# A change to a kernel

A Trainium2 kernel in Tile for eight cores. Each change is traced through the code before it is run; then its result is given, and at the end why.

## The inputs

From the reference program:

~~~python
D_MODEL = 1024
BATCH = 1
SEQ = 256
DEPTH = 2
D_MIX = D_MODEL
CONV_CH = D_MIX // 2
SGU_CH = D_MIX - CONV_CH
CONV_GROUPS = 8
SGU_HEADS = 4
SGU_HEAD_DIM = SGU_CH // SGU_HEADS
CONV_WIDTH = 31
CHUNK = 128
D_IN = 2 * CONV_CH + 2 * SGU_CH
D_FF = 2816
N_EXPERTS = 8
TOP_K = 2
N_DENSE = (DEPTH + 1) // 2
N_MOE = DEPTH // 2
EPS = 1e-6
DEPTH_2 = 1
N_META = 16
BLOCK = 128
PAD = BLOCK - N_META
HEAD_DIM = 64
SB_HEADS = 8
SB_WIDTH = SB_HEADS * HEAD_DIM
SWA_Q_HEADS = 16
SWA_KV_HEADS = 2
SWA_GROUP = SWA_Q_HEADS // SWA_KV_HEADS
SWA_WIDTH = SWA_Q_HEADS * HEAD_DIM
SWA_KV_WIDTH = SWA_KV_HEADS * HEAD_DIM
WINDOW = 128
ROPE_THETA = 10000.0
RMS_EPS = 1e-6
SPLITS = (SB_WIDTH, SB_WIDTH, SB_WIDTH, SWA_WIDTH, SWA_KV_WIDTH, SWA_KV_WIDTH, SB_WIDTH, SWA_WIDTH, D_MODEL, D_MODEL)
IN_COLS = sum(SPLITS)
_drawn_inputs = setup_float32
def setup_float32(seed=0):
    out = dict(first_inputs(seed))
    for name, value in second_inputs(seed + 1).items():
        if name != "x":
            out[name + "_2"] = value
    return out
def setup_float32(seed=0):
    import zlib
    import numpy as np
    out = dict(_drawn_inputs(seed))
    spreads = {}
    factors = {'conv_nb': 3.478,
     'sgu_nb': 3.863,
     'norm_gain_2': 7.977,
     'attn_sinks_2': 8.0,
     'final_norm_gain_2': 2.707}
    for name, (base, spread) in spreads.items():
        noise = np.random.default_rng([zlib.crc32(name.encode()), seed]).standard_normal(out[name].shape)
        drawn = base * np.exp(spread * noise) if base else spread * noise
        out[name] = __import__('jax').numpy.asarray(drawn.astype(out[name].dtype))
    for name, factor in factors.items():
        out[name] = (out[name] * factor).astype(out[name].dtype)
    return out
def setup_inputs():
    return {k: jnp.asarray(v).astype(jnp.bfloat16) for k, v in setup_float32(0).items()}
~~~

## The kernel

This version passes the check below. Parts that the changes do not touch are left out, as marked.

~~~python
import ml_dtypes
import numpy as np
from concourse import mybir
import concourse.bass as bass
BF = mybir.dt.bfloat16
F16 = mybir.dt.float16
F32 = mybir.dt.float32
I32 = mybir.dt.int32
ALU = mybir.AluOpType
AF = mybir.ActivationFunctionType
AX = mybir.AxisListType
EPS = 1e-6
NC8 = ("core_a", "core_b", "hbm")
def input_shard_spec():
    a = NC8
    return {
        "conv_w": (None, None, None, a),
        "conv_b": (None, a),
        "conv_ng": (None, a),
        "conv_nb": (None, a),
        "sgu_ng": (None, a),
        "sgu_nb": (None, a),
# ... lines 23 to 40 left out
def _tables():
    inv = 10000.0 ** (-np.arange(32, dtype=np.float32) / 32)
    pos = np.arange(272, dtype=np.float32)
    ang = inv[:, None] * pos[None, :]
    c, s = np.cos(ang), np.sin(ang)
    cs = np.concatenate([c, c, -s, s], 0)
    i = np.arange(128)
    ident = np.eye(128, dtype=np.float32)
    ustrict = (i[:, None] < i[None, :]).astype(np.float32)
    uincl = (i[:, None] <= i[None, :]).astype(np.float32)
    NEG = -1e30
    sbm = np.where((127 - i)[None, :] >= i[:, None], NEG, 0)
    m = np.arange(16)
    sw0 = np.zeros((128, 144), np.float32)
    sw0[:, :16] = np.where(i[:, None] < 112 + m[None, :], 0, NEG)
    sw0[:, 16:] = np.where(i[None, :] <= i[:, None], 0, NEG)
    sw1 = np.zeros((128, 256), np.float32)
    sw1[:, :128] = np.where(i[None, :] > i[:, None], 0, NEG)
    sw1[:, 128:] = np.where(i[None, :] <= i[:, None], 0, NEG)
    qc = np.concatenate([c, c, c, c], 0)[:, 16:]
    qs = np.concatenate([-s, s, -s, s], 0)[:, 16:]
    swap = ident[:, i ^ 32]
    f32 = np.concatenate([cs, qc, qs], 1).astype(np.float32)
    msk = np.concatenate([sbm, sw0, sw1], 1).astype(ml_dtypes.bfloat16)
    f16 = np.concatenate([ustrict, uincl, swap], 1).astype(np.float16)
    return f32, f16, msk
def kernel(tc, ins, outs):
    nc = tc.nc
    G8 = [list(range(8))]
    V, A, P, T, SY = nc.vector, nc.scalar, nc.gpsimd, nc.tensor, nc.sync
    ET = mybir.EngineType
    tf32, tf16, tmsk = _tables()
    cf32 = nc.inline_tensor(tf32, name="cf32")
    cf16 = nc.inline_tensor(tf16, name="cf16")
    cmsk = nc.inline_tensor(tmsk, name="cmsk")
    from contextlib import ExitStack
    es = ExitStack()
    with es:
        es.enter_context(tc.manual_schedule(engines={ET.SP, ET.Activation, ET.DVE, ET.PE, ET.Pool}))
        cst = es.enter_context(tc.sbuf_pool(name="cst", bufs=1))
        wp = es.enter_context(tc.sbuf_pool(name="wp", bufs=1))
        ap = es.enter_context(tc.sbuf_pool(name="ap", bufs=1))
        tp = es.enter_context(tc.sbuf_pool(name="tp", bufs=3))
        pp = es.enter_context(tc.psum_pool(name="pp", bufs=7))
        pw = es.enter_context(tc.psum_pool(name="pw", bufs=1))
        cnt = [0]
        def psum(shape, dt=F32):
            cnt[0] += 1
            n = 1
            for s in shape[1:]:
                n *= s
            full = pp.tile([128, 512 if dt == F32 else 1024], dt, name=f"ps{cnt[0]}", tag="ps")
            v = full[: shape[0], :n]
            if len(shape) == 3:
                v = v.rearrange("p (a b) -> p a b", a=shape[1])
            return v
        def tmp(shape, dt, tag, bufs=None):
            cnt[0] += 1
            n = 1
            for v_ in shape[1:]:
                n *= v_
            if dt == F32 and 192 <= n <= 280:
                full = tp.tile([128, 280], F32, name=f"{tag}_{cnt[0]}", tag="g", bufs=14)
                v = full[: shape[0], :n]
                return v.rearrange("p (a b) -> p a b", a=shape[1]) if len(shape) == 3 else v
            return tp.tile(list(shape), dt, name=f"{tag}_{cnt[0]}", tag=tag, **({"bufs": bufs} if bufs else {}))
        x_sb = ap.tile([128, 2, 1024], BF, name="x_sb", tag="big4", bufs=1)
        xin = ins["x"][0].rearrange("(s p) f -> p s f", p=128)
        SY.dma_start(out=x_sb[:, 0, :], in_=xin[:, 0, :])
        A.dma_start(out=x_sb[:, 1, :], in_=xin[:, 1, :])
        gmr = cst.tile([8, 128], BF, name="gmr")
        A.dma_start(out=gmr[:], in_=ins["norm_mix"][0].rearrange("(j p) -> j p", j=8))
        pid = SY.partition_id()
        vr = cst.tile([66, 128], BF, name="vr")
        sgw = cst.tile([128, 2, 128], BF, name="sgw")
        c16 = cst.tile([128, 384], F16, name="c16")
        ustr16, uinc16, swap16 = c16[:, 0:128], c16[:, 128:256], c16[:, 256:384]
        sng = cst.tile([128, 2, 64], BF, name="sng")
        snb = cst.tile([128, 2, 64], BF, name="snb")
        cb = cst.tile([1, 2, 64], BF, name="cb")
        sgb = cst.tile([1, 2, 128], BF, name="sgb")
        vr2 = cst.tile([5, 128], BF, name="vr2")
        ones16 = cst.tile([128, 128], F16, name="ones16")
        onesq = cst.tile([128, 128], BF, name="onesq")
        identbf = cst.tile([128, 128], BF, name="identbf")
        Cs = [ap.tile([128, 288], F16, name=f"C{l}") for l in range(2)]
        with tc.manual_schedule(engines={ET.Pool}):
            P.memset(onesq[:], 1.0)
            P.affine_select(out=identbf[:], in_=onesq[:], pattern=[[-1, 128]], base=0, channel_multiplier=1, compare_op=ALU.is_equal, fill=0.0)
            P.dma_start(out=vr[0:62, 0:64], in_=ins["conv_w"].rearrange("l t o c -> (l t o) c"))
            P.dma_start(out=vr[62:64, 0:64], in_=ins["conv_ng"][:, :])
            P.dma_start(out=vr[64:66, 0:64], in_=ins["conv_nb"][:, :])
            P.memset(ones16[:], 1.0)
            for l in range(2):
                P.memset(Cs[l][:, 0:32], 0.0)
# ... lines 136 to 140 left out
        queue, after = [], [None]
        def ld(out, in_):
            i = SY.dma_start(out=out, in_=in_)
            if after[0] is not None:
                tc.add_manual_dep(i.ins, after[0].ins.name, mybir.DependencyInfo(mybir.DependencyClass.Sync, mybir.DependencyReason.DATA), reason="loads wait for the exchange")
                after[0] = None
            return i
        def pump(n, gate=None):
            after[0] = gate
            for _ in range(n):
                if queue:
                    queue.pop(0)()
            after[0] = None
        def load_mixer(l):
            win_v = ins["w_in"][l].rearrange("(j p) f -> p j f", p=128) if l == 0 else ins["w_in"][l].rearrange("(p j) f -> p j f", j=8)
            w = wp.tile([128, 8, 320], BF, name=f"win{l}", tag=f"win{l}")
            for dst, src in (
# ... lines 158 to 165 left out
            o = wp.tile([128, 8, 128], BF, name=f"wout{l}")
# ... lines 167 to 174 left out
        xo = ap.tile([128, 2, 128], BF, name="xo")
# ... lines 176 to 180 left out
        fw = wp.tile([128, 8, 352], BF, name="fwg", tag="shA")
        fu = wp.tile([128, 8, 352], BF, name="fwu", tag="shB")
# ... lines 183 to 185 left out
        fd = wp.tile([128, 3, 1024], BF, name="fwd", tag="shC")
        for k in range(3):
            n = 128 if k < 2 else 96
            queue.append(lambda k=k, n=n: ld(fd[0:n, k, :], ins["ffn_wd"][0, 128 * k : 128 * k + n, :]))
        load_mixer(1)
        rt = cst.tile([128, 8], BF, name="rt")
        CS = cst.tile([128, 272], F32, name="CS")
        iota = cst.tile([128, 256], F16, name="iota")
        qcs = cst.tile([128, 512], F32, name="qcs")
        queue.append(lambda: ld(rt[:], ins["moe_router"][0]))
        mt = cst.tile([16, 1024], BF, name="mt")
        gn2 = cst.tile([128, 8], BF, name="gn2")
        snk = cst.tile([128, 2], BF, name="snk")
        fngb = cst.tile([128, 128], BF, name="fngb")
        msk = cst.tile([128, 528], BF, name="msk")
        sbm, sw0, sw1 = msk[:, 0:128], msk[:, 128:272], msk[:, 272:528]
        def load_expert(c):
            c0 = 256 * c
            w = wp.tile([128, 3, 2048], BF, name=f"mw{cnt[0]}_{c}", tag="mw", bufs=6)
            cnt[0] += 1
            wg = w[:, 0, :].rearrange("p (j f) -> p j f", j=8)
            wu = w[:, 1, :].rearrange("p (j f) -> p j f", j=8)
# ... lines 208 to 211 left out
            for k in range(2):
                queue.append(lambda k=k: ld(wd[:, k, :], ins["moe_wd"][0, 0, c0 + 128 * k : c0 + 128 * k + 128, :]))
            return wg, wu, wd, w
        ring = [load_expert(c) for c in range(6)]
        busy = cst.tile([128, 512], BF, name="busy")
        wps = pw.tile([128, 512], F32, name="wps")
        V.memset(busy[:], 0.0)
        mhalf = cst.tile([128, 4], F32, name="mhalf")
        V.memset(mhalf[:], -0.5)
        facs = cst.tile([128, 4], F32, name="facs")
        for i, c in enumerate((0.125, 0.0625, 0.5, -0.125)):
            V.memset(facs[:, i : i + 1], c)
        mean16 = cst.tile([128, 1], F16, name="mean16")
        V.memset(mean16[:], 1.0 / 1024.0)
        ident16 = cst.tile([128, 128], F16, name="ident16")
        ident32 = cst.tile([128, 128], F32, name="ident32")
        def powh(v, shape):
            y = tmp(shape, F32, "nwy", 6)
            P.tensor_tensor(out=y[:], in0=v, in1=mhalf[: shape[0], : shape[1]], op=ALU.pow)
            return y
        def rsqrt(v, shape, scale=1.0):
            t = tmp(shape, F32, "nwa", 6)
            V.tensor_scalar(out=t[:], in0=v, scalar1=scale, scalar2=EPS, op0=ALU.mult, op1=ALU.add)
            return powh(t[:], shape)
        def bcast_rows(r, dst=None):
            ps = psum([128, 256])
            for s in range(2):
                T.matmul(ps[:, 128 * s : 128 * s + 128], lhsT=r[:, s : s + 1].to_broadcast([128, 128]), rhs=ident32[:], start=True, stop=True)
            rb = tmp([128, 256], F32, "rb") if dst is None else dst
            A.copy(out=rb[:], in_=ps)
            return rb
        def warm(n):
            for _ in range(n):
                T.matmul(wps[:], lhsT=busy[:, 0:128], rhs=busy[:], start=True, stop=True)
        def halves(f):
            r = []
            for s in range(2):
                c = slice(128 * s, 128 * s + 128)
                ps = psum([128, 128])
                f(ps, c)
                r.append((ps, c))
            return r
        turn = [0]
        def opening(outs, stream=None):
            turn[0] += stream is None
            cm = tc.collective(replica_groups=G8, stream=stream or f"s{turn[0] % 2}", shared_outs=outs, sems=len(outs))
            return cm, cm.__enter__()
        def send(pairs, opened=None, stream=None):
            cm, cc = opened or opening([d for d, _, _ in pairs], stream)
            for (d, s_, kw), sem in zip(pairs, cc.sems):
                cc.remote_dma_broadcast_einops(d, s_, remote_sem=sem, **kw)
            for (d, _, _), sem in zip(pairs, cc.sems):
                cc.wait_inc(sem, 16, acquire=[d])
            cm.__exit__(None, None, None)
        def AGP(j):
            return dict(repeat="R (a j) t -> S (R a) j t", sizes=dict(j=j))
        ALLP = dict(repeat="R p c -> S p R c")
        dummy = cst.tile([128, 1], F32, name="dummy")
        def table(f):
            A.activation(out=dummy[:], in_=mhalf[:, 0:1], func=f)
        table(AF.Gelu)
        id2 = cst.tile([128, 64], BF, name="id2")
# ... lines 274 to 277 left out
        junk = ap.tile([128, 1024], BF, name="junk0", tag="xe", bufs=1)
        junk2 = ap.tile([128, 1024], BF, name="junk1", tag="O16", bufs=1)
        warm(4)
        pts = [psum([128, 4, 256], BF), psum([128, 4, 256], BF)]
        pgm = psum([128, 8], BF)
# ... lines 283 to 289 left out
        gm0f = cst.tile([128, 8], F32, name="gm0f")
        V.tensor_copy(gm0f[:], pgm)
        xg = ap.tile([128, 8, 256], F16, name="xg0", tag="xg", bufs=2)
        va = tmp([128, 2], F32, "va", 1)
        for j in (0, 4, 1, 5, 2, 6, 3, 7):
            if j >= 4:
                A.activation(out=xg[:, j, :], in_=pts[j // 4][:, j % 4, :], func=AF.Copy, scale=gm0f[:, j : j + 1])
            else:
                V.tensor_scalar(out=xg[:, j, :], in0=pts[j // 4][:, j % 4, :], scalar1=gm0f[:, j : j + 1], scalar2=None, op0=ALU.mult)
            if j == 0:
                V.tensor_scalar(out=va[:], in0=ss0[:], scalar1=1 / 1024.0, scalar2=EPS, op0=ALU.mult, op1=ALU.add)
# ... lines 301 to 303 left out
        cw2 = cst.tile([128, 2, 16], BF, name="cw2")
        V.memset(cw2[64:128], 0.0)
        vc = cst.tile([128, 66], F32, name="vc")
        cng = [vc[0:64, 62:63], vc[0:64, 63:64]]
        cnb = [vc[0:64, 64:65], vc[0:64, 65:66]]
        Dg = [cst.tile([128, 16, 64], BF, name=f"D{l}") for l in range(2)]
        wsT = [cst.tile([128, 128], F16, name=f"wsT{l}") for l in range(2)]
        def prep_taps():
            V.tensor_copy(vr[:, 64:128], vr[:, 0:64])
            pvr = psum([128, 66], BF)
            T.transpose(pvr, vr[:], identbf[0:66, 0:66])
            V.tensor_copy(vc[:], pvr)
            vcl = vc[:, 0:62].rearrange("p (l t) -> p l t", l=2)
            V.tensor_scalar(out=cw2[0:64], in0=vcl[0:64, :, 0:31:2], scalar1=0.5, scalar2=None, op0=ALU.mult)
            V.tensor_scalar(out=cw2[64:128, :, 0:15], in0=vcl[64:128, :, 1:31:2], scalar1=0.5, scalar2=None, op0=ALU.mult)
        def diag(eng, l, i0=0, i1=16):
            eng.tensor_tensor(out=Dg[l][:, i0:i1, :], in0=id2[:].unsqueeze(1).to_broadcast([128, i1 - i0, 64]), in1=cw2[:, l, i0:i1].unsqueeze(2).to_broadcast([128, i1 - i0, 64]), op=ALU.mult)
        xres = ap.tile([128, 256], F32, name="xres0", tag="xres", bufs=2)
        nfc = cst.tile([128, 5], F32, name="nfc")
        nf = [nfc[:, 0:1], nfc[:, 1:2]]
        nm1, nfin, ng2c = nfc[:, 2:3], nfc[:, 3:4], nfc[:, 4:5]
        def prep_res():
            pxo = psum([128, 256], BF)
            for s in range(2):
                T.transpose(pxo[:, 128 * s : 128 * s + 128], xo[:, s, :], identbf[:])
            V.tensor_copy(xres[:], pxo)
            pn = psum([128, 5], BF)
            T.transpose(pn, vr2[:], identbf[0:5, 0:5])
            V.tensor_copy(nfc[:], pn)
        def prep_sgu():
            pw = psum([128, 2, 128], BF)
            for l in range(2):
                T.transpose(pw[:, l, :], sgw[:, l, :], identbf[:])
            for l in range(2):
                V.tensor_tensor(out=wsT[l][:], in0=pw[:, l, :], in1=uinc16, op=ALU.mult)
        def scaled(x, g):
            xg_ = tmp([128, 256], F32, "xrg")
            P.tensor_scalar(out=xg_[:], in0=x[:], scalar1=g, scalar2=None, op0=ALU.mult)
            return xg_
        def mixer(l, xg, get_r, xres, nwarm, nload, jord=range(8), early=None, mid=None, after=None):
            w = win[l]
            jord = list(jord)
            Y = ap.tile([128, 8, 256], F16, name=f"Y{l}", tag="Y", bufs=1)
            hv = len(xg.shape) == 4
            pag = psum([128, 256])
            for j in jord:
                T.matmul(pag, lhsT=w[:, j, 0:128], rhs=xg[:, :, j, :] if hv else xg[:, j, :], start=(j == jord[0]), stop=(j == jord[-1]))
                if early and j == jord[3]:
                    early()
            r = get_r()
            yopen = opening([Y[64:128], Y[0:64]])
            Rb = bcast_rows(r)
            puv = []
            for s in range(2):
                ps = psum([128, 192])
                for j in range(8):
                    T.matmul(ps, lhsT=xg[:, s, j, :] if hv else xg[:, j, 128 * s : 128 * s + 128], rhs=w[:, j, 128:320], start=(j == 0), stop=(j == 7))
                puv.append(ps)
            ag = tmp([128, 256], F32, "ag")
# ... lines 363 to 365 left out
            C = Cs[l]
# ... lines 367 to 411 left out
            ys = ap.tile([64, 256], F16, name=f"ys{l}")
            V.tensor_copy(ys[:], pys)
            yc = ap.tile([64, 256], F16, name=f"yc{l}")
            pump(nload, A.activation(out=yc[:], in_=pn, func=AF.Silu, scale=cng[l], bias=cnb[l]))
            send([(Y[64:128], ys[:], AGP(8)), (Y[0:64], yc[:], AGP(8))], yopen)
            if after:
                after()
            warm(nwarm)
            return halves(lambda ps, c: [T.matmul(ps, lhsT=wout[l][:, j, :], rhs=Y[:, j, c], start=(j == 0), stop=(j == 7)) for j in range(8)])
        def token_sum(ST, n):
            ss = tmp([128, n], F32, f"ssr{n}", 2)
            V.tensor_reduce(out=ss[:], in_=ST[:].rearrange("p r c -> p c r"), axis=AX.X, op=ALU.add)
            return ss
        def gained(out, pss, gcol, xrg):
            for ps, c in pss:
                V.scalar_tensor_tensor(out=out[:, c], in0=ps, scalar=gcol, in1=xrg[:, c], op0=ALU.mult, op1=ALU.add)
        def residual_gather(pss, x, xrg, gcol, name, nload, nbusy):
            h16 = tmp([128, 256], F16, "h16", 2)
            xn = ap.tile([128, 256], F32, name="x" + name, tag="xres", bufs=2)
# ... lines 431 to 435 left out
            pump(nload, i)
            warm(nbusy)
            pst = psum([128, 2])
            for s in range(2):
# ... lines 440 to 442 left out
            XG = ap.tile([128, 2, 8, 128], F16, name="xg" + name, tag="xg", bufs=2)
            ST = ap.tile([128, 8, 2], F32, name="st" + name, tag="st", bufs=2)
            send([(XG[:, 0], h16[:, 0:128], AGP(8)), (XG[:, 1], h16[:, 128:256], AGP(8)), (ST[:], s16[:], ALLP)])
            return xn, XG, lambda: powh(token_sum(ST, 2)[:], [128, 2])
        xrg0 = []
        def early0():
            prep_taps()
            diag(P, 0, 0, 9)
        def after0():
            prep_res()
            xrg0.append(scaled(xres, nf[0]))
        po = mixer(0, xg, lambda: r, xres, 8, 4, (0, 4, 1, 5, 2, 6, 3, 7), early0, prep_sgu, after0)
        xm, XG, get_r = residual_gather(po, xres, xrg0[0], nf[0], "f0", 11, 3)
        PT = ap.tile([128, 2, 8, 128], F16, name="PT0", tag="big4", bufs=1)
        RX = ap.tile([128, 2, 8, 128], F16, name="rx0", tag="RX", bufs=1)
        fT = ap.tile([128, 2, 3, 128], F16, name="fT", tag="xe", bufs=1)
        fh = ap.tile([128, 1024], F16, name="fh", tag="O16", bufs=1)[:, 0:768].rearrange("p (s f) -> p s f", s=2)
        V.memset(fh[:, :, 352:384], 0.0)
        def ffn_in(w, s):
            ps = psum([128, 352])
            for j in range(8):
                T.matmul(ps, lhsT=XG[:, s, j, :], rhs=w[:, j, :], start=(j == 0), stop=(j == 7))
            return ps
        def ffn_act(s, pg, pu):
            sg = ap.tile([128, 512], F32, name=f"fsg{s}", tag="eq", bufs=1)[:, 0:352]
            A.activation(out=sg, in_=pg, func=AF.Silu, scale=r[:, s : s + 1])
            V.scalar_tensor_tensor(out=fh[:, s, 0:352], in0=pu, scalar=r[:, s : s + 1], in1=sg, op0=ALU.mult, op1=ALU.mult)
        def ffn_turn(s):
            pt = psum([128, 3, 128], F16)
            for t in range(3):
                T.transpose(pt[:, t, :], fh[:, s, 128 * t : 128 * t + 128], ident16[:])
            V.tensor_copy(fT[:, s], pt)
        def ffn_down(s):
            for g in range(2):
                if g and not s:
                    ffn_turn(1)
                ps = psum([128, 4, 128])
                for S in range(4):
                    for t in range(3):
                        cw = (128, 128, 96)[t]
                        d0 = 512 * g + 128 * S
                        T.matmul(ps[:, S, :], lhsT=fd[0:cw, t, d0 : d0 + 128], rhs=fT[0:cw, s, t, :], start=(t == 0), stop=(t == 2))
                i = (V.tensor_copy if g else A.copy)(out=PT[:, s, 4 * g : 4 * g + 4, :], in_=ps)
            return i
        pg0 = ffn_in(fw, 0)
        r = get_r()
# ... lines 489 to 498 left out
        table(AF.Gelu)
        send([(RX[:, s], PT[:, s], dict(rearrange="R p S t -> S p R t")) for s in range(2)])
        ps = []
        for s in range(2):
            warm(4 if s else 1)
            p_ = psum([128, 128])
            for j in range(8):
                T.matmul(p_, lhsT=ident16[:], rhs=RX[:, s, j, :], start=(j == 0), stop=(j == 7))
            ps.append((p_, slice(128 * s, 128 * s + 128)))
        xf, XG, get_r = residual_gather(ps, xm, xmg, nm1, "m1", 11, 2)
        xfg = scaled(xf, nf[1])
        rtg = cst.tile([128, 8], F32, name="rtg")
        V.tensor_scalar(out=rtg[:], in0=rt[:], scalar1=nf[1], scalar2=None, op0=ALU.mult)
        ngc = cst.tile([128, 1], F32, name="ngc")
        V.tensor_tensor(out=ngc[:], in0=nfin, in1=ng2c, op=ALU.mult)
        nfin2 = cst.tile([128, 1], F32, name="nfin2")
# ... lines 515 to 517 left out
        oh = cst.tile([128, 8], F32, name="oh")
        V.memset(oh[:], 0.0)
        V.memset(oh[:, bass.ds(vpid, 1)], 1.0)
        warm(5)
        W2A = wp.tile([128, 8, 256], BF, name="W2A", tag="shA")
        W2B = wp.tile([128, 8, 128], BF, name="W2B", tag="shB")
        W2C = wp.tile([128, 8, 256], BF, name="W2C", tag="shC")
        w2v = ins["w_in_2"][0].rearrange("(p j) f -> p j f", j=8)
        quarter = pid // 4
        def ldw2(dst, d0, src, n):
            queue.append(lambda: ld(dst[:, :, d0 : d0 + n], w2v[:, :, bass.ds(src, n)]))
        wtail = wp.tile([128, 2560], BF, name="wtail", tag="win0")
# ... lines 530 to 532 left out
        def load_small():
            queue.append(lambda: (ld(mt[:], ins["meta_tokens_2"][:, :]), ld(gn2[:], ins["norm_gain_2"][0].rearrange("(p j) -> p j", j=8))))
        def load_keys():
            ldw2(W2A, 128, 2560 + quarter * 64, 64)
            queue.append(lambda: ld(CS[:], cf32[:, 0:272]))
            ldw2(W2A, 0, 512 + pid * 64, 64)
            ldw2(W2B, 0, 1536 + pid * 128, 128)
        def load_queries():
            ldw2(W2A, 64, pid * 64, 64)
            ldw2(W2D, 192, 1024 + pid * 64, 64)
            queue.append(lambda: ld(qcs[:], cf32[:, 272:784]))
            ldw2(W2D, 256, 2688 + quarter * 64, 64)
            queue.append(lambda: (ld(msk[:], cmsk[:]), ld(snk[:], ins["attn_sinks_2"][:, :].to_broadcast([128, 2]))))
            ldw2(W2D, 0, 2816 + pid * 64, 64)
            ldw2(W2D, 64, 3328 + pid * 128, 128)
        def load_last():
            queue.append(lambda: ld(wbw, ins["w_branch_swa_2"][0].rearrange("(p j) f -> p j f", j=8)))
            queue.append(lambda: ld(wbs, ins["w_branch_sb_2"][0].rearrange("(p j) f -> p j f", j=4)))
            ldw2(W2C, 0, 4352 + pid * 128, 128)
            ldw2(W2C, 128, 5376 + pid * 128, 128)
            queue.append(lambda: ld(fngb[:], ins["final_norm_gain_2"][:].rearrange("(a f) -> a f", a=1).to_broadcast([128, 128])))
            queue.append(lambda: ld(wo2, ins["w_out_2"][0].rearrange("(p j) f -> p j f", j=8)))
        po = mixer(1, XG, get_r, xf, 5, 4)
        W2D = wp.tile([128, 8, 320], BF, name="W2D", tag="win1")
        load_small()
        xm = ap.tile([128, 256], F32, name="xm1", tag="xres", bufs=2)
        for ps, c in po:
            V.tensor_tensor(out=xm[:, c], in0=xf[:, c], in1=ps, op=ALU.add)
        hi = tmp([128, 256], F16, "h16", 2)
        gained(hi, po, nf[1], xfg)
        sq = tmp([128, 256], BF, "sq", 2)
        A.activation(out=sq[:], in_=xm[:], func=AF.Square)
        warm(2)
        prt = psum([128, 2, 9])
        for s in range(2):
# ... lines 568 to 570 left out
        PK = ap.tile([128, 2, 9], F32, name="PK")
# ... lines 572 to 575 left out
        XP = ap.tile([128, 2, 128], F16, name="XP")
        i = V.tensor_copy(XP[:], pxt)
        pump(len(queue), i)
        XT = ap.tile([128, 8, 2, 128], F16, name="XT", tag="xg", bufs=2)
        PR = ap.tile([128, 8, 18], F32, name="PR")
        send([(PR[:], PK[:].rearrange("p s c -> p (s c)"), ALLP),
              (XT[:].rearrange("p r s f -> p r (s f)"), XP[:].rearrange("p s f -> p (s f)"), ALLP)])
        warm(8)
        raw = token_sum(PR, 18)[:].rearrange("p (s c) -> p s c", s=2)
        rin = tmp([128, 2], F32, "rin", 1)
# ... lines 586 to 599 left out
        T.matmul(ppos[:, 2, :], lhsT=ones16[:], rhs=mask[:, 1, :], start=False, stop=True)
        warm(1)
        mr = tmp([128, 2], F32, "mr", 1)
        V.tensor_tensor(out=mr[:], in0=mask[:, :, 8], in1=r[:], op=ALU.mult)
        pos = ap.tile([128, 2, 9], F32, name="pos")
        gate = ap.tile([128, 2, 9], F32, name="gate")
        K = ap.tile([128, 272], F16, name="Ksb")
        Q = ap.tile([128, 256], F16, name="Qsb")
        Kw = ap.tile([128, 272], F16, name="Kw")
        VV = ap.tile([128, 3, 128], F16, name="VV")
        def gates():
# ... lines 611 to 625 left out
            cnt_i = ap.tile([128, 1], I32, name="cnti")
            V.tensor_copy(cnt_i[:], mxc[:])
            return cnt_i
        idd = cst.tile([128, 2, 64], F16, name="idd")
        def meta_path():
            gn2f = cst.tile([128, 8], F32, name="gn2f")
# ... lines 632 to 635 left out
            mn = ap.tile([128, 1024], F16, name="mnorm", tag="eq", bufs=1)[0:16, :]
# ... lines 637 to 643 left out
            XM = ap.tile([128, 8, 16], F16, name="XM")
            V.tensor_tensor(out=XM[:], in0=pmt, in1=gn2f[:].unsqueeze(2).to_broadcast([128, 8, 16]), op=ALU.mult)
            xmeta.append(XM)
            yield
        xmeta = []
        def meta_keys(XM):
            pm = psum([128, 2, 128])
            for j in range(8):
                T.matmul(pm[0:64, 0, 0:16], lhsT=W2A[:, j, 0:64], rhs=XM[:, j, :], start=(j == 0), stop=(j == 7))
            for j in range(8):
                T.matmul(pm[:, 1, 0:16], lhsT=W2A[:, j, 128:256], rhs=XM[:, j, :], start=(j == 0), stop=(j == 7))
            return pm
        def meta_rotate(pm):
            t16 = tmp([128, 16], F16, "mt16", 1)
            V.tensor_tensor(out=t16[:], in0=pm[:, 1, 0:16], in1=CS[:, 0:16], op=ALU.mult)
            V.tensor_copy(K[0:64, 0:16], pm[0:64, 0, 0:16])
            pr = psum([128, 16])
            T.matmul(pr, lhsT=idd[:].rearrange("p a b -> p (a b)"), rhs=t16[:], start=True, stop=True)
            V.tensor_copy(Kw[:, 0:16], pr)
        def combine_matrices(base, SR):
            for s in range(2):
                eq = ap.tile([128, 8, 128], F16, name=f"eq{base}{s}", tag="eq", bufs=1)
                V.tensor_tensor(out=eq[:], in0=iota[:, base : base + 128].unsqueeze(1).to_broadcast([128, 8, 128]), in1=pos[:, s, 0:8].unsqueeze(2).to_broadcast([128, 8, 128]), op=ALU.is_equal)
                yield
                P.tensor_tensor(out=eq[:], in0=eq[:], in1=gate[:, s, 0:8].unsqueeze(2).to_broadcast([128, 8, 128]), op=ALU.mult)
                yield
                pS = psum([128, 8, 128], F16)
                for e in range(8):
                    T.transpose(pS[:, e, :], eq[:, e, :], ident16[:])
                V.tensor_copy(SR[:, :, 128 * s : 128 * s + 128], pS)
                yield
        def gather_tokens(base):
            Gt = tmp([128, 2, 128], F16, "Gt", 1)
            for s in range(2):
                V.tensor_scalar(out=Gt[:, s, :], in0=iota[:, base : base + 128], scalar1=ppos[:, s, 8:9] if base == 0 else pos[:, s, 8:9], scalar2=mr[:, s : s + 1], op0=ALU.is_equal, op1=ALU.mult)
            xe = ap.tile([128, 8, 128], F16, name=f"xe{base}", tag="xe", bufs=1)
            for b in range(4):
                ps = psum([128, 2, 128])
                for j in range(2):
                    for s in range(2):
                        T.matmul(ps[:, j, :], lhsT=XT[:, 2 * b + j, s, :], rhs=Gt[:, s, :], start=(s == 0), stop=(s == 1))
                (A.copy if b % 2 == 0 else V.tensor_copy)(out=xe[:, 2 * b : 2 * b + 2, :], in_=ps)
            return xe
        def scatter_send(base, po, tag):
            O16 = ap.tile([128, 8, 128], F16, name=f"O16{base}", tag="O16", bufs=1)
            A.copy(out=O16[:, 0:4, :], in_=po[0].rearrange("p (a b) -> p a b", a=4))
            i = V.tensor_copy(O16[:, 4:8, :], po[1].rearrange("p (a b) -> p a b", a=4))
            if base == 0:
                load_queries()
                load_last()
                pump(2, i)
            RE = ap.tile([128, 8, 128], F16, name=f"RE{base}", **tag)
            send([(RE[:], O16[:], dict(rearrange="R p S t -> S p R t"))], stream="rest" if base else None)
            return RE
        def combine(RE, SR):
            return halves(lambda ps, c: [T.matmul(ps, lhsT=RE[:, e, :], rhs=SR[:, e, c], start=(e == 0), stop=(e == 7)) for e in range(8)])
        def chain(*gs):
            for g in gs:
                yield from g
        SR = ap.tile([128, 8, 256], F16, name="SR", tag="big4", bufs=1)
        xe = gather_tokens(0)
        cnt_i = gates()
        side = chain(combine_matrices(0, SR), meta_path())
        po = [psum([128, 512]), psum([128, 512])]
        fe = ap.tile([128, 22, 128], F16, name="fe0", tag="fe", bufs=1)
        tq = ap.tile([128, 2, 256], F16, name="tq")
        for v in (tq[64:128, 0, :], tq[0:64, 1, :], K[64:128, :], Q[64:128, :], VV[:, 0, :]):
            P.memset(v, 0.0)
        pump(len(queue))
        xmn = ap.tile([128, 256], F32, name="xmn", tag="xa", bufs=1)
        P.tensor_scalar(out=xmn[:], in0=xm[:], scalar1=ngc[:], scalar2=None, op0=ALU.mult)
        def down(c):
            for i, h in ((0, 0), (0, 1), (1, 0), (1, 1)) if c < 10 else ((0, 0), (1, 0), (0, 1), (1, 1)):
                t = 2 * c + i
                T.matmul(po[h], lhsT=fe[:, t, :], rhs=ring[c][2][:, i, 512 * h : 512 * h + 512], start=(t == 0), stop=(t == 21), skip_group_check=True)
            if c + 6 < 11:
                ring.append(load_expert(c + 6))
                if c + 6 == 10:
                    load_keys()
                pump(len(queue))
        for c in range(11):
            wg, wu = ring[c][0:2]
            pg = psum([128, 2, 128])
            pu = psum([128, 2, 128])
            for (pz, wz) in ((pg, wg), (pu, wu)):
                for i in range(2):
                    for j in range(8):
                        T.matmul(pz[:, i, :], lhsT=wz[:, j, 128 * i : 128 * i + 128], rhs=xe[:, j, :], start=(j == 0), stop=(j == 7))
            if c > 0:
                down(c - 1)
            sg = tmp([128, 2, 128], F32, "msg")
            A.activation(out=sg[:], in_=pg, func=AF.Silu)
            V.tensor_tensor(out=fe[:, 2 * c : 2 * c + 2, :], in0=pu, in1=sg[:], op=ALU.mult)
            next(side, None)
        most = nc.values_load(cnt_i[0:1, 0:1], min_val=0, max_val=256)
        down(10)
        for _ in side:
            pass
        RE = scatter_send(0, po, dict(tag="RX", bufs=1))
        rest = list(queue)
        queue.clear()
        with tc.If(most > 128):
            SR1 = ap.tile([128, 8, 256], F16, name="SR1", tag="Y", bufs=1)
            for _ in combine_matrices(128, SR1):
                pass
            xe1 = gather_tokens(128)
            oacc = ap.tile([128, 2, 512], F32, name="oacc", tag="fe", bufs=1)
            V.memset(oacc[:], 0.0)
            with tc.For_i(0, 2816, 256, hint_engines=()) as c0:
                w = wp.tile([128, 3, 2048], BF, name="mwo", tag="mw", bufs=6)
                for i, nm in enumerate(("moe_wg", "moe_wu")):
                    ld(w[:, i, :].rearrange("p (j f) -> p j f", j=8), ins[nm][0, 0].rearrange("(j p) f -> p j f", p=128)[:, :, bass.ds(c0, 256)])
                wd = w[:, 2, :].rearrange("p (k f) -> p k f", k=2)
                for k in range(2):
                    ld(wd[:, k, :], ins["moe_wd"][0, 0, bass.ds(c0 + 128 * k, 128), :])
                ph = psum([128, 512])
                for j in range(8):
                    T.matmul(ph, lhsT=xe1[:, j, :], rhs=w[:, 0:2, 256 * j : 256 * j + 256], start=(j == 0), stop=(j == 7))
                sg = tmp([128, 256], F32, "sg")
                A.activation(out=sg[:], in_=ph[:, 0:256], func=AF.Silu)
                f1 = tmp([128, 256], F16, "h16", 2)
                V.tensor_tensor(out=f1[:], in0=ph[:, 256:512], in1=sg[:], op=ALU.mult)
                pt = psum([128, 2, 128], F16)
                for i in range(2):
                    T.transpose(pt[:, i, :], f1[:, 128 * i : 128 * i + 128], ident16[:])
                ft = tmp([128, 2, 128], F16, "sq", 2)
                V.tensor_copy(ft[:], pt)
                for h in range(2):
                    pd = psum([128, 512])
                    for i in range(2):
                        T.matmul(pd, lhsT=ft[:, i, :], rhs=wd[:, i, 512 * h : 512 * h + 512], start=(i == 0), stop=(i == 1))
                    V.tensor_tensor(out=oacc[:, h, :], in0=oacc[:, h, :], in1=pd, op=ALU.add)
            RE1 = scatter_send(128, [oacc[:, 0, :], oacc[:, 1, :]], dict(tag="xg", bufs=2))
            for ps, c in combine(RE1, SR1):
                V.tensor_tensor(out=xm[:, c], in0=xm[:, c], in1=ps, op=ALU.add)
                gained(xmn, [(ps, c)], ngc[:], xmn)
        queue.extend(rest)
        XN = ap.tile([128, 2, 8, 128], F16, name="XN", tag="fe", bufs=1)
        ST2 = ap.tile([128, 8, 4], F32, name="ST2")
        nopen = opening([XN[:, 0], XN[:, 1], ST2[:]])
        V.tensor_copy(W2A[:, :, 192:224], W2A[:, :, 160:192])
        V.tensor_copy(W2A[:, :, 224:256], W2A[:, :, 128:160])
        warm(5)
        pacc = combine(RE, SR)
        table(AF.Exp)
        pm = meta_keys(xmeta[0])
        warm(1)
        xn16 = tmp([128, 256], F16, "h16", 2)
        gained(xn16, pacc, ngc[:], xmn)
        x2 = ap.tile([128, 256], F32, name="x2")
        for ps, c in pacc:
            V.tensor_tensor(out=x2[:, c], in0=xm[:, c], in1=ps, op=ALU.add)
        sq1 = tmp([128, 256], BF, "sq", 2)
        i = A.activation(out=sq1[:], in_=x2[:], func=AF.Square)
        pump(len(queue), i)
        sq2 = tmp([128, 256], BF, "sq", 2)
        V.scalar_tensor_tensor(out=sq2[:], in0=x2[:], scalar=nfin2[:], in1=x2[:], op0=ALU.mult, op1=ALU.mult)
        meta_rotate(pm)
        ps = psum([128, 2, 2])
        for s in range(2):
            for i, sq in enumerate((sq1, sq2)):
                T.matmul(ps[:, s, i : i + 1], lhsT=sq[:, 128 * s : 128 * s + 128], rhs=mean16[:], start=True, stop=True)
        s2p = tmp([128, 2, 2], F32, "s2p", 1)
        V.tensor_scalar(out=s2p[:, 0, :], in0=ps[:, :, 0], scalar1=EPS / 8, scalar2=None, op0=ALU.add)
        V.scalar_tensor_tensor(out=s2p[:, 1, :], in0=s2p[:, 0, :], scalar=EPS, in1=ps[:, :, 1], op0=ALU.mult, op1=ALU.add)
        send([(XN[:, 0], xn16[:, 0:128], AGP(8)), (XN[:, 1], xn16[:, 128:256], AGP(8)), (ST2[:], s2p[:].rearrange("p c s -> p (c s)"), ALLP)], nopen)
        xa = ap.tile([128, 256], F32, name="xa", tag="xa", bufs=1)
        A.activation(out=xa[:], in_=x2[:], func=AF.Copy, scale=nfin)
        ss = token_sum(ST2, 4)
        S2 = powh(ss[:, 2:4], [128, 2])
        r1 = powh(ss[:, 0:2], [128, 2])
        pkw, pq = psum([128, 256]), psum([128, 256])
        for s in range(2):
            for ps, w, c0 in ((pkw, W2A, 128), (pq, W2B, 0)):
                for j in range(8):
                    T.matmul(ps[:, 128 * s : 128 * s + 128], lhsT=w[:, j, c0 : c0 + 128], rhs=XN[:, s, j, :], start=(j == 0), stop=(j == 7))
        tk = tmp([128, 256], F16, "tk", 1)
        V.tensor_tensor(out=tk[:], in0=pkw, in1=CS[:, 16:272], op=ALU.mult)
        sh = tmp([128, 2], BF, "sh", 1)
        V.tensor_copy(sh[:], S2[:])
        sl = tmp([128, 2], BF, "sl", 1)
        V.tensor_tensor(out=sl[:], in0=S2[:], in1=sh[:], op=ALU.subtract)
        SX = tmp([128, 4, 2], F32, "SX", 1)
        V.tensor_tensor(out=SX[:], in0=facs[:].unsqueeze(2).to_broadcast([128, 4, 2]), in1=S2[:].unsqueeze(1).to_broadcast([128, 4, 2]), op=ALU.mult)
        S8, S16, hS, nS8 = SX[:, 0, :], SX[:, 1, :], SX[:, 2, :], SX[:, 3, :]
        nsnk = tmp([128, 2], F32, "nsnk", 1)
        P.tensor_scalar(out=nsnk[:], in0=snk[:], scalar1=-1.0, scalar2=None, op0=ALU.mult)
        Scs = [tmp([128, 280], F32, "Sc", 2) for _ in range(2)]
        for b in range(2):
            P.memset(Scs[b][:, 0:1], 1.0)
        q16 = tmp([128, 256], F16, "q16", 1)
        A.copy(out=q16[:], in_=pq)
        qcos = tmp([128, 256], F16, "qcos", 1)
        V.tensor_tensor(out=qcos[:], in0=pq, in1=qcs[:, 0:256], op=ALU.mult)
        pS = psum([128, 256])
        for b in range(2):
            for i, v in enumerate((sh, sl)):
                T.matmul(pS[:, 128 * b : 128 * b + 128], lhsT=v[:, b : b + 1].to_broadcast([128, 128]), rhs=identbf[:], start=(i == 0), stop=(i == 1))
        Sb = ap.tile([128, 256], F32, name="Sb")
        A.copy(out=Sb[:], in_=pS)
        pkr = psum([128, 256])
        T.matmul(pkr, lhsT=idd[:].rearrange("p a b -> p (a b)"), rhs=tk[:], start=True, stop=True)
        pqr = psum([128, 256])
        T.matmul(pqr, lhsT=swap16, rhs=q16[:], start=True, stop=True)
        V.tensor_tensor(out=Kw[:, 16:272], in0=pkr, in1=Sb[:], op=ALU.mult)
        qsin = tmp([128, 256], F16, "qsin", 1)
# ... lines 850 to 857 left out
        def gate_matmuls(b):
            pg = psum([128, 192])
            for j in range(8):
                T.matmul(pg, lhsT=XN[:, b, j, :], rhs=W2D[:, j, 0:192], start=(j == 0), stop=(j == 7))
            return pg
        def value_matmuls(s):
            pv = psum([128, 128])
            for j in range(8):
                T.matmul(pv, lhsT=XN[:, s, j, :], rhs=W2D[:, j, 192:320], start=(j == 0), stop=(j == 7))
            return pv
        pvm = psum([16, 128])
        for j in range(8):
# ... lines 870 to 891 left out
        def row_max(b):
            V.tensor_reduce(out=mx[:, b, :], in_=psw[b][:, :, 0 : bands[b][0]], axis=AX.X, op=ALU.max)
        def minus_max(b):
            V.scalar_tensor_tensor(out=nm[:, b, :], in0=mx[:, b, :], scalar=nS8[:, b : b + 1], in1=nsnk[:], op0=ALU.mult, op1=ALU.min)
        def exps(b):
            n = bands[b][0]
            A.activation(out=bbs[b][:, 0 : 144 + 128 * b], in_=pzs[b][:, 0 : 144 + 128 * b], func=AF.Tanh, scale=S16[:, b : b + 1])
            p16 = tmp([128, 2, 256], F16, "swp16", 2)
            for h in range(2):
                A.activation(out=p16[:, h, 0:n], in_=psw[b][:, h, 0:n], func=AF.Exp, scale=S8[:, b : b + 1], bias=nm[:, b, h : h + 1], accum_out=sm_[:, b, h : h + 1])
            pr.append(p16)
        def beta(b):
            n = 144 + 128 * b
            V.tensor_scalar(out=bbs[b][:, 0:n], in0=bbs[b][:, 0:n], scalar1=-0.5, scalar2=0.5, op0=ALU.mult, op1=ALU.add)
        def stick(b):
            n = 144 + 128 * b
            Sc = Scs[b]
            V.tensor_tensor_scan(out=Sc[:, 1 : n + 1], data0=bbs[b][:, 0:n], data1=bbs[b][:, 0:n], initial=1.0, op0=ALU.mult, op1=ALU.bypass)
            W = tmp([128, 272], F16, "Wsb", 2)
            P.tensor_tensor(out=W[:, (n - 1) :: -1] if b else W[:, 143::-1], in0=Sc[:, 0:n], in1=Sc[:, 1 : n + 1], op=ALU.subtract)
            Ws.append(W)
        def values(s, pv):
            V.tensor_scalar(out=VV[:, 1 + s, :], in0=pv, scalar1=S2[:, s : s + 1], scalar2=None, op0=ALU.mult)
# ... lines 915 to 942 left out
        for b in range(2):
            z_ = ap.tile([128, 192], F32, name=f"sz{b}")
# ... lines 945 to 947 left out
        for b in range(2):
            ch = ((0, 0), (1, 16)) if b == 0 else ((1, 0), (2, 128))
            pt = [psum([128, 2, 128], F16) for _ in range(2)]
            for i, (vi, c0) in enumerate(ch):
# ... lines 952 to 954 left out
            A.copy(out=PTt[:, 0], in_=pt[0])
            (V.tensor_copy if b else A.copy)(out=PTt[:, 1], in_=pt[1])
            pts.append((PTt, ch))
        sgs = []
        def merge_gate(i):
            ps = psum([128, 256])
            zs = tmp([128, 256], F32, "gs", 2)
            o = ap.tile([128, 256], F32, name=f"sgm{i}")
            sgs.append(o)
            for half in range(2):
                for j in range(4 * half, 4 * half + 4):
                    T.matmul(ps, lhsT=W2C[:, j, 128 * i : 128 * i + 128], rhs=XN[:, :, j, :], start=(j == 0), stop=(j == 7))
                if half == 1:
                    V.tensor_tensor(out=zs[:], in0=ps, in1=Sb[:], op=ALU.mult)
                    A.activation(out=o[:], in_=zs[:], func=AF.Tanh, scale=0.5)
                yield
# ... lines 971 to 983 left out
        ot = ap.tile([128, 2, 192], BF, name="ot")
        osw = ap.tile([128, 256], BF, name="osw")
        pow_ = psum([128, 256], BF)
        for b, W in enumerate(Ws):
# ... lines 988 to 991 left out
            WT = tmp([128, 3, 128], F16, "WT", 2)
# ... lines 993 to 1004 left out
        osb = ap.tile([64, 256], BF, name="osb")
# ... lines 1006 to 1013 left out
        OB = ap.tile([128, 4, 256], BF, name="OB", tag="O16", bufs=1)
        OW = ap.tile([128, 8, 256], BF, name="OW", tag="Y", bufs=1)
        send([(OW[:], osw[:], AGP(8)), (OB[:], osb[:], AGP(4))])
        pyw = psum([128, 256])
        for j in range(8):
# ... lines 1019 to 1022 left out
        mg = ap.tile([128, 256], BF, name="mg")
        pyb = halves(lambda ps, c: [T.matmul(ps, lhsT=wbs[:, j, :], rhs=OB[:, j, c], start=(j == 0), stop=(j == 3)) for j in range(4)])
        for ps, c in pyb:
            V.scalar_tensor_tensor(out=t1[:, c], in0=sgs[0][:, c], scalar=1.0, in1=ps, op0=ALU.add, op1=ALU.mult)
            V.tensor_tensor(out=mg[:, c], in0=t1[:, c], in1=t2[:, c], op=ALU.add)
        MG = ap.tile([128, 2, 8, 128], BF, name="MG", tag="RX", bufs=1)
        send([(MG[:, s], mg[:, 128 * s : 128 * s + 128], AGP(8)) for s in range(2)])
        pxa = psum([128, 2, 128])
        for s in range(2):
            T.transpose(pxa[:, s, :], xa[:, 128 * s : 128 * s + 128], ident32[:])
        xtok = ap.tile([128, 2, 128], F32, name="xtok")
        for s in range(2):
            A.activation(out=xtok[:, s, :], in_=pxa[:, s, :], func=AF.Copy, scale=r1[:, s : s + 1])
        warm(5)
        hh = ap.tile([128, 2, 128], F32, name="hh")
        sf = ap.tile([128, 2], F32, name="sf")
        fjunk = ap.tile([128, 2, 128], F16, name="fjunk")
        hg = ap.tile([128, 2, 128], F16, name="hg")
# ... lines 1041 to 1047 left out
        FF = ap.tile([128, 2, 8, 128], F16, name="FF", tag="xg", bufs=2)
        SF = ap.tile([128, 8, 2], F32, name="SF", tag="st", bufs=2)
        send([(FF[:, 0], hg[:, 0, :], ALLP), (SF[:], sf[:], ALLP), (FF[:, 1], hg[:, 1, :], ALLP)])
        rf = rsqrt(token_sum(SF, 2)[:], [128, 2])
        ob = ap.tile([128, 2, 1024], BF, name="ob", tag="big4", bufs=1)
        outv = outs[0][0].rearrange("(s p) f -> p s f", p=128)
        for s in range(2):
            for h in range(2):
                V.tensor_scalar(out=ob[:, s, 512 * h : 512 * h + 512].rearrange("p (r f) -> p r f", r=4), in0=FF[:, s, 4 * h : 4 * h + 4], scalar1=rf[:, s : s + 1], scalar2=None, op0=ALU.mult)
                (SY if h else A).dma_start(out=outv[:, s, 512 * h : 512 * h + 512], in_=ob[:, s, 512 * h : 512 * h + 512])
~~~

## The check

Each version is built for the chip and then run in the instruction-level simulator with its race detector on. The run must end, and the outputs must be finite and agree with the reference within bounds. A version can fail by a data race, a semaphore race, a deadlock, NaN or inf, wrong values, a read of memory that it has not written, or a refusal by the build. The simulator fills memory that was never written with NaN and refuses most reads of bytes that still belong to an earlier tile. Tile gives a tile its slot at its first write; tiles of one tag take their slots in the order in which the code first writes them, while other ready work may be reordered; a deadlock over slots is found when the kernel is built.

## Change 1, to the kernel above

~~~diff
--- before.py
+++ after.py
@@ -684,7 +684,7 @@
                         T.matmul(ps[:, j, :], lhsT=XT[:, 2 * b + j, s, :], rhs=Gt[:, s, :], start=(s == 0), stop=(s == 1))
                 (A.copy if b % 2 == 0 else V.tensor_copy)(out=xe[:, 2 * b : 2 * b + 2, :], in_=ps)
             return xe
-        def scatter_send(base, po, tag):
+        def scatter_send(base, po, RE, opened):
             O16 = ap.tile([128, 8, 128], F16, name=f"O16{base}", tag="O16", bufs=1)
             A.copy(out=O16[:, 0:4, :], in_=po[0].rearrange("p (a b) -> p a b", a=4))
             i = V.tensor_copy(O16[:, 4:8, :], po[1].rearrange("p (a b) -> p a b", a=4))
@@ -692,9 +692,7 @@
                 load_queries()
                 load_last()
                 pump(2, i)
-            RE = ap.tile([128, 8, 128], F16, name=f"RE{base}", **tag)
-            send([(RE[:], O16[:], dict(rearrange="R p S t -> S p R t"))], stream="rest" if base else None)
-            return RE
+            send([(RE[:], O16[:], dict(rearrange="R p S t -> S p R t"))], opened)
         def combine(RE, SR):
             return halves(lambda ps, c: [T.matmul(ps, lhsT=RE[:, e, :], rhs=SR[:, e, c], start=(e == 0), stop=(e == 7)) for e in range(8)])
         def chain(*gs):
@@ -739,7 +737,6 @@
         down(10)
         for _ in side:
             pass
-        RE = scatter_send(0, po, dict(tag="RX", bufs=1))
         rest = list(queue)
         queue.clear()
         with tc.If(most > 128):
@@ -773,11 +770,15 @@
                     for i in range(2):
                         T.matmul(pd, lhsT=ft[:, i, :], rhs=wd[:, i, 512 * h : 512 * h + 512], start=(i == 0), stop=(i == 1))
                     V.tensor_tensor(out=oacc[:, h, :], in0=oacc[:, h, :], in1=pd, op=ALU.add)
-            RE1 = scatter_send(128, [oacc[:, 0, :], oacc[:, 1, :]], dict(tag="xg", bufs=2))
+            RE1 = ap.tile([128, 8, 128], F16, name="RE1", tag="xg", bufs=2)
+            scatter_send(128, [oacc[:, 0, :], oacc[:, 1, :]], RE1, opening([RE1[:]], "rest"))
             for ps, c in combine(RE1, SR1):
                 V.tensor_tensor(out=xm[:, c], in0=xm[:, c], in1=ps, op=ALU.add)
                 gained(xmn, [(ps, c)], ngc[:], xmn)
         queue.extend(rest)
+        RE = ap.tile([128, 8, 128], F16, name="RE0", tag="RX", bufs=1)
+        reopen = opening([RE[:]])
+        scatter_send(0, po, RE, reopen)
         XN = ap.tile([128, 2, 8, 128], F16, name="XN", tag="fe", bufs=1)
         ST2 = ap.tile([128, 8, 4], F32, name="ST2")
         nopen = opening([XN[:, 0], XN[:, 1], ST2[:]])
@@ -787,7 +788,7 @@
         pacc = combine(RE, SR)
         table(AF.Exp)
         pm = meta_keys(xmeta[0])
-        warm(1)
+        warm(3)
         xn16 = tmp([128, 256], F16, "h16", 2)
         gained(xn16, pacc, ngc[:], xmn)
         x2 = ap.tile([128, 256], F32, name="x2")
@@ -803,6 +804,7 @@
         for s in range(2):
             for i, sq in enumerate((sq1, sq2)):
                 T.matmul(ps[:, s, i : i + 1], lhsT=sq[:, 128 * s : 128 * s + 128], rhs=mean16[:], start=True, stop=True)
+        warm(1)
         s2p = tmp([128, 2, 2], F32, "s2p", 1)
         V.tensor_scalar(out=s2p[:, 0, :], in0=ps[:, :, 0], scalar1=EPS / 8, scalar2=None, op0=ALU.add)
         V.scalar_tensor_tensor(out=s2p[:, 1, :], in0=s2p[:, 0, :], scalar=EPS, in1=ps[:, :, 1], op0=ALU.mult, op1=ALU.add)
~~~

### Trace

1. Hunks in order.
 - `scatter_send(base, po, RE, opened)`: the signature changes. The destination tile and an already opened collective now come in as arguments; the body's own `ap.tile(... name=f"RE{base}", **tag)` and the `return RE` go. `send` is given `opened`.
 - The call `RE = scatter_send(0, po, dict(tag="RX", bufs=1))` before `tc.If(most > 128)` is removed.
 - Inside the If: `RE1` is allocated from tag `xg` (bufs=2), then `opening([RE1[:]], "rest")` runs, then the scatter.
 - After `queue.extend(rest)`: `RE` from tag `RX`, `reopen = opening([RE[:]])`, `scatter_send(0, po, RE, reopen)`.
 - `warm(1)` becomes `warm(3)` after `meta_keys`; a `warm(1)` is added between the mean matmuls and `s2p`. Both write `wps` only.

2. Names. `combine(RE, SR)` follows the new `RE = ap.tile(...)`, so `RE` exists in time. `combine(RE1, SR1)` follows the new `RE1`. In the body, `RE[:]` is the parameter: `RE1` for base 128 and `RE` for base 0. `po` is bound at `po = [psum([128, 512]), psum([128, 512])]`; the If rebinds `w`, `wd`, `sg`, `ph`, `f1`, `pt`, `ft`, `pd`, `i`, `h`, `ps`, `c`, but never `po`. The late call therefore gets the expert's two banks.

3. Do the `po` banks survive the If? They belong to tag `ps` with 7 slots. Their last write is `down(10)`: t = 20 and 21 for h 0, then t = 20 and 21 for h 1, the last with stop. Their readers, `A.copy(out=O16[:, 0:4, :], in_=po[0]...)` and `V.tensor_copy(O16[:, 4:8, :], po[1]...)`, now stand after the If, so two slots stay taken and five remain. Within the If, `combine_matrices` takes one `pS` per s, read at once by a `V.tensor_copy`; `gather_tokens` takes one `ps` per b, evacuated at once. Each For_i trip takes `ph`, `pt`, `pd`, `pd`: four tiles, each read within the trip. `combine` takes two. No moment needs more than five.

4. Could slots go round in strict rotation, so that the eighth tile waits on `po`? The expert loop answers. `po` is first written in `down(0)`, at c = 1, and stays open to c = 10, while each trip writes a new `pg` and `pu`: c = 1 to 10 alone gives 20 tiles. A strict rotation of 7 would hang on `po` there, and that code passes. Slots are taken from what is free, so holding `po` longer only narrows the choice to five.

5. Can something in the If overwrite the held sums? Banks belong to live tiles, and a `start=True` matmul clears only the written-bits of its own bank, not data, as the Trainium skill's PSUM page states. The groups in `po` are already closed, and nothing adds to them later. The data read at the copies are the finished sums.

6. Tag `O16`, bufs=1. Before the change, base 0 was written first and base 128 second; now `O16128` is first (inside the If) and `O160` after. `O16128` is read by the send within the If, which waits with `cc.wait_inc(sem, 16, acquire=[d])`. `O160` needs that slot after the If, and none of the readers of `O16128` stands behind `O160`. The later user `OB` comes after both. No cycle over slots follows.

7. Tag `xg`, bufs=2. The order of first writes is xg0, xgf0, xgm1, XT, RE1, FF. `RE1` can take the slot of xgm1, whose last readers are in `mixer(1, ...)`. `XT`, still read by `gather_tokens(128)` in the If, holds the other slot. `opening` on `RE1` now precedes the `O16128` writes instead of following them; is anything needed by those writes stuck behind it? The copies read `oacc`, produced by the loop above the opening, and the only tile slot that `opening` needs is the freed xgm1 slot. No wait points back.

8. Tag `RX`, bufs=1: rx0, RE0, MG. rx0's last readers are the eight matmuls per s before `residual_gather(ps, xm, ...)`, long finished. MG follows `combine(RE, SR)`. No live holder remains when `reopen` claims the slot.

9. Streams. `turn[0] += stream is None` counts `reopen` and `nopen` but not "rest". Before, the order was RE (turn k+1), "rest", XN (turn k+2). Now it is "rest", RE (k+1), XN (k+2). The alternation of s0 and s1 is unchanged, and "rest" is still used once only. `nopen` is still opened after RE's send has been written. Do two sends share a semaphore? RE's opening has `sems=1` on its own stream, and XN's three are on the other. No increment of one can meet a wait of the other.

10. Do all cores take the same side of `tc.If`? `most` comes from `cnt_i`, formed in `gates`, which is partly left out; the diff does not touch it. RE's exchange is outside the If in both versions, so this question is not made worse.

11. The load queue. Load expert runs at c = 0 to 4 in `down`; at c = 4, `c + 6 == 10` adds `load_keys()` and `pump(len(queue))` empties the list. `down(5)` to `down(10)` add nothing. With the scatter removed, `rest = list(queue)` is an empty list. After `queue.extend(rest)`, `scatter_send(0, ...)` calls `load_queries()` and `load_last()` and `pump(2, i)`: the two loads are `W2A[:, :, 64:128]` and `W2D[:, :, 192:256]`, gated on `i`, the DVE copy just above. The remainder goes out at `pump(len(queue), i)` after `sq1`, as earlier.

12. Is anything read before these later loads? `meta_keys` reads W2A columns 0:64 and 128:256; the two `V.tensor_copy(W2A...)` read 128:192. All of those come from `load_keys`. Columns 64:128 have no reader among those lines. `W2D` is read only in `value_matmuls` and `gate_matmuls`, after XN arrives, and `qcs`, `msk`, `snk`, `fngb` likewise after the second pump. Every load is written ahead of its reader in code, so Tile orders the pair.

13. Values. In the If, `xm` and `xmn` receive only RE1's contribution; after it, `pacc = combine(RE, SR)` is added into `x2` and `xn16`. `SR` (tag big4) is not touched in the If; `SR1` uses tag Y. The sums are the same terms.

14. Other tags. `oacc` takes tag fe after `fe0`'s last reader, `down(10)`; `XN` follows. The moved scatter reads `po`, not `fe0`, and the send reads O160. No link between the fe tag and the late scatter exists.

15. The warm matmuls write `wps`, the only tile of pool `pw`; nothing reads it. On TensorE they stand between `meta_keys` and `meta_rotate`, and after the mean matmuls. The DVE reads of `ps[:, :, 0]` are in another bank, so the collision rule for one bank and quadrant, which the Trainium skill's PSUM page warns of, is not met.

16. Forecast: every moved read keeps its producer, and no wait was lost, since the removed call's waits reappear in the late call. The riskiest new access is the copy of `po` after the If; it is closed by the free-slot use seen in the expert loop and by the in-code order of `down(10)` ahead of the copies. What remains uncertain is the left-out `gates` and the builder's treatment of PSUM tiles live over an If. A pass is expected.

Verdict before the run: it passes the check (chance of passing: 84 in 100).

### Result

The version deadlocked.

~~~text
concourse.bass_interp.DeadlockException: Deadlock detected!
Tile ps161_1562 (needed by I-1557, BassTileConditionalBlock from kernel.py::742) is waiting for a slot of tag 'ps' of pool 'pp' (bufs=7); only 2 of that tag's slots are held (by ps115_993, ps116_994), but this control-flow block can't start until as many are free as its body uses.
If the tiles on a line above must be live at the same time, raise bufs= for their tag or give some of them another tag.
Core 0, ins I-1685, InstRemoteDMABroadcastHostgenTriggerAnt from kernel.py::258 deadlocked waiting for instruction I-1557, BassTileConditionalBlock from kernel.py::742 to start in instruction I-1685
Core 0, ins I-1686, InstRegisterAlu from kernel.py::258 deadlocked waiting for instruction I-1685, InstRemoteDMABroadcastHostgenTriggerAnt from kernel.py::258 to start in instruction I-1686
Core 0, ins I-1688, InstTensorCopy from kernel.py::689 deadlocked waiting for instruction I-1658, InstTensorCopy from kernel.py::689 to start in instruction I-1688
Core 0, ins I-1688, InstTensorCopy from kernel.py::689 deadlocked waiting for instruction I-1557, BassTileConditionalBlock from kernel.py::742 to start in instruction I-1688
Core 0, ins I-1689, InstTensorCopy from kernel.py::690 deadlocked waiting for instruction I-1658, InstTensorCopy from kernel.py::689 to start in instruction I-1689
Core 0, ins I-1689, InstTensorCopy from kernel.py::690 deadlocked waiting for instruction I-1557, BassTileConditionalBlock from kernel.py::742 to start in instruction I-1689
Core 0, ins I-1690, InstDMACopy from kernel.py::143 deadlocked waiting for instruction I-1689, InstTensorCopy from kernel.py::690 to complete in instruction I-1690
Core 0, ins I-1690, InstDMACopy from kernel.py::143 deadlocked waiting for instruction I-1557, BassTileConditionalBlock from kernel.py::742 to start in instruction I-1690
[cut]
~~~

## Trying a fix

The message, which is cut, says that the block at line 742, `with tc.If(most > 128)`, cannot start until as many `ps` slots are free as its body uses, while `ps115_993` and `ps116_994` hold 2 of 7. These are the two tiles of `po`: last written in `down(10)`, they are now read only by the copies of I-1688 and I-1689, which wait for I-1557. The body writes 2 + 4 + 4 + 2 tiles of tag `ps`, so it evidently reserves more than the five left. Moving the whole scatter past the If set this off. Both copies must precede the If, while opening and send can follow. The filled `O160` then holds the single `O16` slot across the If, so `O16128` needs another tag; `xe` is free once the loop has read `xe1`.

~~~diff
--- before.py
+++ after.py
@@ -685,6 +685,6 @@
                 (A.copy if b % 2 == 0 else V.tensor_copy)(out=xe[:, 2 * b : 2 * b + 2, :], in_=ps)
             return xe
-        def scatter_send(base, po, RE, opened):
-            O16 = ap.tile([128, 8, 128], F16, name=f"O16{base}", tag="O16", bufs=1)
+        def scatter_pack(base, po, tag):
+            O16 = ap.tile([128, 8, 128], F16, name=f"O16{base}", tag=tag, bufs=1)
             A.copy(out=O16[:, 0:4, :], in_=po[0].rearrange("p (a b) -> p a b", a=4))
             i = V.tensor_copy(O16[:, 4:8, :], po[1].rearrange("p (a b) -> p a b", a=4))
@@ -693,4 +693,6 @@
                 load_last()
                 pump(2, i)
+            return O16
+        def scatter_send(O16, RE, opened):
             send([(RE[:], O16[:], dict(rearrange="R p S t -> S p R t"))], opened)
         def combine(RE, SR):
@@ -738,4 +740,5 @@
         for _ in side:
             pass
+        O16 = scatter_pack(0, po, "O16")
         rest = list(queue)
         queue.clear()
@@ -772,5 +775,6 @@
                     V.tensor_tensor(out=oacc[:, h, :], in0=oacc[:, h, :], in1=pd, op=ALU.add)
             RE1 = ap.tile([128, 8, 128], F16, name="RE1", tag="xg", bufs=2)
-            scatter_send(128, [oacc[:, 0, :], oacc[:, 1, :]], RE1, opening([RE1[:]], "rest"))
+            ropen = opening([RE1[:]], "rest")
+            scatter_send(scatter_pack(128, [oacc[:, 0, :], oacc[:, 1, :]], "xe"), RE1, ropen)
             for ps, c in combine(RE1, SR1):
                 V.tensor_tensor(out=xm[:, c], in0=xm[:, c], in1=ps, op=ALU.add)
@@ -779,5 +783,5 @@
         RE = ap.tile([128, 8, 128], F16, name="RE0", tag="RX", bufs=1)
         reopen = opening([RE[:]])
-        scatter_send(0, po, RE, reopen)
+        scatter_send(O16, RE, reopen)
         XN = ap.tile([128, 2, 8, 128], F16, name="XN", tag="fe", bufs=1)
         ST2 = ap.tile([128, 8, 4], F32, name="ST2")
~~~

Both `po` slots come free before the If, so its body finds all seven as in the passing kernel. `O16128` is 2 KiB per partition, the size `xe` already has, and follows the last read of `xe1`, so no space is added and no slot needed by the body is held outside. The first two loads and `rest` return to their earlier place. The remaining risk is the order of the `rest` exchange and the late `RE` exchange on their streams. Chance of passing: 82 in 100.

The patched version passed the check.

The run confirms that the copies before the If free the slots its body waited for; the patched version was not run on a chip. "Both copies must precede the If" is too strong: a body using at most five `ps` slots would also do. The patch cures the fault for the check. It gives up the late copies and late first loads, keeping the late opening and send. No run tested the `xe` hunk alone.

## Why change 1 failed

The rule comes from the message, for this block and tag `ps`: the control-flow block can't start until as many slots of that tag are free as its body uses. A tile held across the block, whose only release stands behind it, can therefore block it for good. The passing kernel was protected by `RE = scatter_send(0, po, dict(tag="RX", bufs=1))`, which stood before `tc.If(most > 128)` and so read both tiles of `po` first.

On a chip. The build stops while the instructions are being ordered, so no program exists and nothing reaches a chip.

The trace in hindsight. Step 3 failed with "No moment needs more than five": it took peak liveness inside the If as the requirement. Step 4 repeated this with "narrows the choice to five", carrying the unrolled expert loop's slot-by-slot waiting over to a block that is scheduled as one unit. Asking who frees `po`'s slots before the If can start, with 12 body tiles against seven slots, would have exposed the risk. Step 16 named the builder's treatment of PSUM tiles live over an If as uncertain, yet called the late copy of `po` "closed by the free-slot use seen in the expert loop", which is step 4's false inference again, and forecast a pass.

Smaller corrections. In step 4, trip 1 writes `pg` and `pu` before `down(0)`, so 18 such tiles follow while `po` is open, not 20; the point stands. In step 6, `cc.wait_inc(sem, 16, acquire=[d])` executes no wait itself: it declares the count, and later accesses of the destination `RE1` wait for it; it is no wait on the source `O16128`. In step 11, `ld` clears `after[0]`, so only the first of the two loads carries the dependency on `i`. In step 12, not all the columns that `meta_keys` reads come from `load_keys`: 192:256 are written by the two `V.tensor_copy(W2A...)` lines, which stand before it in the code. That `W2D` is read only in the two named functions cannot be checked either, since lines around `pvm` are left out.

To carry over. When a change moves the readers of a PSUM tile from before a `tc.If` to after it, compare the slots still held across the block with what the whole body uses of that tag, not with its peak of live tiles. If the held tiles' only release stands behind the block, the block can wait for itself.
